# A change to a kernel

A Trainium2 kernel in raw Bass. Each change is traced through the code before it is run; then its result is given, and at the end why.

## The inputs

From the reference program:

~~~python
D_MODEL = 2048
BATCH = 1
SEQ = 256
DEPTH = 2
MIX_WIDTH = D_MODEL
A_HEAD_DIM = 64
A_WIDTH = 3 * D_MODEL // 8
A_Q_HEADS = A_WIDTH // A_HEAD_DIM
A_KV_HEADS = A_Q_HEADS // 3
A_GROUP = A_Q_HEADS // A_KV_HEADS
A_KV_WIDTH = A_KV_HEADS * A_HEAD_DIM
WINDOW = 128
ATTN_BLOCK = 128
ROPE_THETA = 500000.0
ROT_DIM = A_HEAD_DIM // 4
B_WIDTH = D_MODEL // 4
B_CONV_WIDTH = 31
C_HEAD_DIM = 128
C_HEADS = (MIX_WIDTH - A_WIDTH - B_WIDTH) // C_HEAD_DIM
C_WIDTH = C_HEADS * C_HEAD_DIM
C_CONV_WIDTH = 4
CHUNK = 64
EPS = 1e-6
MAX_POS_OFFSET = 4096
COL_SPLITS = (A_WIDTH, A_KV_WIDTH, A_KV_WIDTH, A_WIDTH,
              2 * B_WIDTH, B_WIDTH,
              3 * C_WIDTH, C_HEADS, C_HEADS, C_WIDTH)
IN_COLS = sum(COL_SPLITS)
HEAD_V = 128
N_HEADS_TOTAL = D_MODEL // HEAD_V
DIFF_HEADS = N_HEADS_TOTAL // 2
GLA_HEADS = N_HEADS_TOTAL // 4
RET_HEADS = N_HEADS_TOTAL - DIFF_HEADS - GLA_HEADS
DIFF_QK = HEAD_V // 2
GLA_DK = HEAD_V // 2
GLA_DV = HEAD_V
GLA_TAU = 16.0
def setup_inputs(seed=0):
    out = dict(first_inputs(seed))
    for name, value in second_inputs(seed + 1).items():
        if name != "x":
            out[name + "_2"] = value
    return out
def setup_inputs(seed=0):
    import zlib
    import numpy as np
    out = dict(_drawn_inputs(seed))
    spreads = {}
    factors = {'q_norm_w': 8.0,
     'k_norm_w': 8.0,
     'sinks': 18.779,
     'b_conv_b': 3.23,
     'b_ln_w': 6.011,
     'b_ln_b': 6.714,
     'b_pw_b': 3.665,
     'c_onorm_w': 3.172,
     'gla_gate_b_2': 4.125,
     'head_gain_2': 3.266,
     'ln2_g_2': 3.252,
     'conv_b_2': 3.287,
     'final_g_2': 8.457}
    for name, (base, spread) in spreads.items():
        noise = np.random.default_rng([zlib.crc32(name.encode()), seed]).standard_normal(out[name].shape)
        drawn = base * np.exp(spread * noise) if base else spread * noise
        out[name] = __import__('jax').numpy.asarray(drawn.astype(out[name].dtype))
    for name, factor in factors.items():
        out[name] = (out[name] * factor).astype(out[name].dtype)
    return out
~~~

## The kernel

This version passes the check below. Parts that the changes do not touch are left out, as marked.

~~~python
from contextlib import ExitStack
import math
import numpy as np
import concourse.bass as bass
from concourse import mybir
F32 = mybir.dt.float32
F32R = mybir.dt.float32r
I32 = mybir.dt.int32
ACT = mybir.ActivationFunctionType
ALU = mybir.AluOpType
AX = mybir.AxisListType
MUL, ADD, SUB, MAX, MIN, GE = ALU.mult, ALU.add, ALU.subtract, ALU.max, ALU.min, ALU.is_ge
D, T, IN1, IN2, DFF = 2048, 256, 6668, 6176, 5632
NEG = -1.0e30
LEVELS = (1, 2, 4, 8, 16, 32, 64)
NRAW, NW = 3, 4
KP = 2
def shape_constants():
    f = np.float32
    j = np.arange(128)[:, None]
    i = np.arange(128)[None, :]
    c1 = [np.eye(128), (j <= i) * 1.0, np.where(i >= j, 0.0, NEG)]
# ... lines 23 to 44 left out
    cos = np.tile(np.cos(ang.astype(np.float64)), (4, 1))
    sin = np.tile(np.sin(ang.astype(np.float64)), (4, 1))
# ... lines 47 to 62 left out
    def __init__(self, sem, names):
        self.sem, self.names = sem, names
        self.place = {n: i + 1 for i, n in enumerate(names)}
        self.count = 0
        assert len(self.place) == len(names)
    def __call__(self, name):
        assert self.names[self.count] == name, (name, self.names[self.count])
        self.count += 1
        return self.sem, 1
    def at(self, name):
        return self.sem, self.place[name]
class Count:
    def __init__(self, sem):
        self.sem = sem
    def __call__(self):
        return self.sem, 1
    def at(self, n):
        return self.sem, n + 1
class Chunk:
    def __init__(self, index, phase, l, name, width, kp, tiles):
        self.index, self.phase, self.l, self.name = index, phase, l, name
        self.width, self.kp, self.tiles = width, kp, tiles
        self.end = tiles[-1][0]
class Engine:
    def __init__(self):
        self.evacs, self.gens, self.flags = [], [], set()
    def pump(self):
        for lst in (self.evacs, self.gens):
            for g in list(lst):
                if next(g, "end") == "end":
                    lst.remove(g)
    def until(self, *names):
        while not self.flags.issuperset(names):
            yield
def walk(e, chunks):
    def product(ch):
        for n in range(len(ch.tiles)):
            need = e.needs(ch, n)
            while need not in e.flags:
                e.pump()
            e.tile(ch, n)
            if ch.phase in ("1o", "2o") and ch.name == 3 and n in (2, 4, 6):
                e.flags.add(f"free{n // 2 - 1}")
            if n < len(ch.tiles) - 1:
                e.pump()
# ... lines 108 to 121 left out
    def enter(r):
        e.flags.intersection_update({f"{n}{c}" for n in ("free", f"h{r}") for c in range(4)} | {"prm", "set up"})
# ... lines 124 to 180 left out
MERGED = {"1o": [k for _, t in MERGE1 for k in t], "2o": [k for _, t in MERGE2 for k in t]}
ROUND = {"1o": 0, "2o": 2}
def plan_of(a):
    plan, chunks = [], {}
    def add(phase, l, name, mat, segs, kts, row0=0, order=None):
        width = sum(s[1] for s in segs)
        kp = kts if kts * width <= KP * 512 else KP
        tiles = []
        for k in order or range(0, kts, kp):
            tiles.append((len(plan), k))
            plan.append((mat, segs, width, row0 + k, kp))
        chunks[phase, l, name] = Chunk(len(chunks), phase, l, name, width, kp, tiles)
# ... lines 193 to 210 left out
def program(nc, a, out):
    with ExitStack() as ctx:
        def sb(name, shape, dt=F32):
            return ctx.enter_context(nc.sbuf_tensor(name, shape, dt))
        def sem(name):
            return ctx.enter_context(nc.semaphore(name))
        def steps(name, names):
            return Steps(sem(name), names)
        def count(name):
            return Count(sem(name))
        T, A, V, G, Y = nc.tensor, nc.scalar, nc.vector, nc.gpsimd, nc.sync
        X = sb("X", [128, 2, D])
        Ah = sb("Ah", [128, 16, 256], F32R)
        Al = sb("Al", [128, 16, 256], F32R)
        RAW = sb("RAW", [128, NRAW, KP * 512])
        WH = sb("WH", [128, NW, KP * 512], F32R)
        WL = sb("WL", [128, NW, KP * 512], F32R)
        GT = sb("GT", [128, 16, 256])
        AR = sb("AR", [128, 16896])
        SM = sb("SM", [128, 768])
        with nc.sbuf_tensor("Zh", [128, 8, 256], F32R) as Zh, nc.sbuf_tensor("Zl", [128, 8, 256], F32R) as Zl:
            pass
        ZA = sb("ZA", [128, 4096])
        ONES = sb("ONES", [128, 128])
        C1 = sb("C1", [128, 1544])
        PRM = sb("PRM", [128, 1258])
        PB = sb("PB", [128, 864])
        PS = ctx.enter_context(nc.psum_tensor("PS", [128, 8, 512], F32))
        scr = nc.dram_tensor("bias_scratch", [8, 128, 512], F32, kind="Internal")
        lt_scr = nc.dram_tensor("lt_scratch", [48, 32, 32], F32, kind="Internal")
        base_scr = nc.dram_tensor("base_scratch", [48, 32, 32], F32, kind="Internal")
        ident = C1[:, 0:128]
        UINC = C1[:, 128:256]
        MINC = C1[:, 256:384]
        MS = [C1[:, 384 + 128 * n:512 + 128 * n] for n in range(7)]
        MATT = C1[:, 1280:1536]
        MCAU = C1[:, 1408:1536]
        INVF = C1[:, 1536:1544]
        EPS = SM[:, 766:767]
        def ar(o, *shape, of=AR):
            n = int(np.prod(shape))
            v = of[:, o:o + n]
            if len(shape) == 2:
                v = v.rearrange("p (a b) -> p a b", b=shape[1])
            elif len(shape) == 3:
                v = v.rearrange("p (a b c) -> p a b c", b=shape[1], c=shape[2])
            return v
        def za(o, *shape):
            return ar(o, *shape, of=ZA)
        def flat(v):
            return v.rearrange("p a b -> p (a b)")
        def two(v):
            return v.rearrange("p (a b) -> p a b", b=256)
        def by128(v):
            return v.rearrange("p (a b) -> p a b", b=128)
        def bank(b, n=512):
            return PS[:, b, 0:n]
        def prow(s):
            return PS[:, 2 * s:2 * s + 2, :].rearrange("p b n -> p (b n)")
        def ptile(s, c):
            return PS[:, 2 * s + c // 2, 256 * (c % 2):256 * (c % 2) + 256]
        plan, chunks = plan_of(a)
        in_order = sorted(chunks.values(), key=lambda ch: ch.index)
        def raw_view(j):
            n = plan[j][4] * plan[j][2]
            return RAW[:, j % NRAW, 0:n] if plan[j][4] == KP else SM[:, 240:240 + n]
# ... lines 277 to 294 left out
        LL = range(2)
        R4, R3, R2 = range(4), range(3), range(2)
# ... lines 297 to 301 left out
        def per_layer(names):
            return [f"{l}.{n}" for l in LL for n in names]
# ... lines 304 to 320 left out
                    ed += [] if name == "uba" else [name + ".g"]
        e_act, e_pe, e_dve = steps("leave1_act", per_layer(ea)), steps("leave1_pe", per_layer(ep)), steps("leave1_dve", per_layer(ed))
        narrow_names = ["1.0", "1.1", "2.0", "2.1"]
        n_act = steps("narrow_act", [f"{p}.{n}" for p in narrow_names for n in ("copy", "out0", "out1")])
        n_pe = steps("narrow_pe", narrow_names)
        ca = ["bexp", "nea", "zab", "zexp", "ul", "edt0", "ext0", "edt1", "ext1", "edt2", "ext2", "nsq0"]
        cp_ = ["gs", "dm0", "dm1", "dm2"]
        cd = ["z", "b1", "beta", "u", "c0", "c1", "ur", "cu", "ce", "sp", "g", "gc", "xg"]
        for g in R3:
            cd += [f"dt{g}0", f"dt{g}1", f"xt{g}0", f"dt{g}2", f"dt{g}3", f"xt{g}1"]
        for r in range(6):
            cp_ += [f"nsum{r}"]
            ca += ([f"nsq{r + 1}"] if r < 5 else []) + [f"nln{r}", f"nrs{r}"]
            cd += [f"nq{r}"]
        cp_ += [f"kbm{g}" for g in R3]
        cd += [f"kb{g}" for g in R3]
        for g in R3:
            cp_ += [f"kk{g}", f"kq{g}"]
            cd += [f"lt{g}", f"it{g}"]
        cp_ += [f"crs{g}" for g in R3]
        cd += [n for g in R3 for n in (f"lx{g}", f"xi{g}")]
        cp_ += [f"ta{g}" for g in R3] + [f"ia5{g}" for g in R3] + [f"it5{g}" for g in R3] + [f"tb{g}" for g in R3]
        cp_ += [f"ia6{g}" for g in R3] + [f"iu6{g}" for g in R3]
        ca += [f"tm{g}" for g in R3] + [f"aa5{g}" for g in R3] + [f"ttm{g}" for g in R3] + [f"aa6{g}" for g in R3]
        cd += [f"im5{g}" for g in R3] + [f"iv6{g}" for g in R3]
# ... lines 346 to 348 left out
        c_act, c_pe, c_dve = steps("c_act", per_layer(ca)), steps("c_pe", per_layer(cp_)), steps("c_dve", per_layer(cd))
# ... lines 350 to 402 left out
        PLACES = 42
        LAST = [8 * p + (17, 17, 17, 15)[p] for p in R4]
# ... lines 405 to 431 left out
        QW, KW, SK, ALG, DTB, LAMP, RDL = [], [], [], [], [], [], []
        rowloads = []
        def row(lst, src, n):
            o = sum(r[2] for r in rowloads)
            rowloads.append((o, src, n))
            lst.append(PB[:, o:o + n])
# ... lines 438 to 451 left out
        ROPE = PB[:, 832:864]
        SINT, COST = ROPE[:, 0:16], ROPE[:, 16:32]
        POS = SM[:, 760:762]
        col, prm_rows = {}, []
        def add_rows(key, src2d):
            col[key] = sum(r.shape[0] for r in prm_rows)
            prm_rows.append(src2d)
        def chan(v):
            return v.rearrange("(c p) -> c p", p=128)
# ... lines 461 to 476 left out
        STAGE = 10752
        def P(key, c=0, n=1):
            return PRM[:, col[key] + c:col[key] + c + n]
        GAIN = [("norm", 0), ("norm", 1), ("ln1", 0), ("ln2", 0), ("ln1", 1), ("ln2", 1)]
        JUNK, NARROW = ar(12288, 512), ar(10240, 256)
        SS = SM[:, 64:72].rearrange("p (t c) -> p t c", t=2)
        RSTD = SM[:, 72:74]
        HOT, RB = AR[0:32, 4096:4608], AR[0:32, 4608:4616]
        BIASROW = [AR[:, 5120 + 512 * h:5632 + 512 * h] for h in range(8)]
        lam0 = [0.8 - 0.6 * math.exp(-0.3 * l) for l in LL]
        Q = ar(0, 18, 256)
        TM, UU = ar(0, 12, 128), ar(1536, 12, 128)
        DT, LT, RV = ar(4608, 12, 128), ar(6144, 12, 128), ar(6144, 12, 128)
        XT, LX = ar(7680, 6, 128), ar(8448, 6, 128)
        KB, AA, TTM = ar(9216, 6, 256), ar(9216, 12, 128), ar(10752, 12, 128)
        NS = [ar(10752 + 512 * i, 512) for i in R3]
        QK, QT, SQT = ar(12288, 2, 1024), ar(14336, 10, 256), ar(14336, 2, 1024)
        PW = ar(4608, 4, 512)
        RT = [ar(16384 + 128 * i, 128).rearrange("p (h d) -> p h d", d=8) for i in R4]
        SBUFS = [ar(12288 + 512 * i, 512) for i in R4]
        OA = ar(0, 6, 256)
        OB = [ar(9216, 512), ar(0, 512)]
        OSQ = [ar(9728, 512), ar(512, 512)]
        TMP, TMF, ACC, HB, TB = za(0, 2, 512), za(0, 1024), za(1024, 4, 256), za(2048, 4, 256), za(2048, 4, 256)
        VV = za(3584, 2, 256)
        LOWER = SM[:, 560:688]
        BASE, BTMP = ZA[0:48, 3072:4096].rearrange("p (c i) -> p c i", i=32), SM[0:48, 272:528]
        BA = SM[:, 80:104].rearrange("p (t n) -> p t n", t=2)
        def tn(o):
            return SM[:, o:o + 12].rearrange("p (t n) -> p t n", t=2)
        BETA, Z, GG, GC = tn(104), tn(116), tn(128), tn(184)
        Zf, Gf, Ef, Uf, Cf = [SM[:, o:o + 12] for o in (116, 128, 140, 152, 164)]
        NEA, XG = SM[:, 176:182], SM[:, 196:202]
        KSS = SM[:, 208:240]
        AM = [SM[:, 240 + 8 * i:242 + 8 * i] for i in R4]
        AES = [SM[:, 242 + 8 * i:244 + 8 * i] for i in R4]
        ARS = [SM[:, 244 + 8 * i:246 + 8 * i] for i in R4]
# ... lines 514 to 516 left out
        RQK, RVV, GV = za(1024, 4, 256), za(2048, 2, 512), za(3072, 2, 512)
        DQ, DV, GQ, GK = ar(0, 8, 256), ar(2048, 2, 1024), ar(4096, 2, 256), ar(4608, 2, 256)
        LA, EE, QKE, GQK = ar(5120, 2, 2, 256), ar(6144, 2, 512), [ar(7168 + 1024 * d, 2, 512) for d in R2], ar(4096, 2, 512)
        SPZ = [[ar(6144 + 1024 * k + 512 * d, 512) for k in R4] for d in R2]
        AT, W2, MB, BI = ar(9216, 4, 2, 256), ar(11264, 2304), ar(13568, 896), ar(4096, 8, 384)
        GA = SM[:, 0:64].rearrange("p (t n) -> p t n", t=2)
        GAT, GW = ar(14464, 2, 256), ar(14976, 2, 256)
        GO, GSQ = [ar(14464 + 1024 * g, 512) for g in R2], [ar(14976 + 1024 * g, 512) for g in R2]
        LM, NL = SM[:, 106:108], SM[:, 104:105]
        DD, E1, E2 = ar(11264, 4, 384), ar(12800, 384), ar(13184, 384)
        R0, RP, RN = ar(13568, 384), ar(13952, 384), ar(14336, 384)
        CO, SI, RO = ar(14720, 256), ar(14976, 256), ar(15232, 128)
        CT, TP, RO_, RSQ = ar(15360, 2, 512), ar(15360, 2, 512), ar(16384, 512), ar(12800, 512)
        LG, RZ, RE, RU, RC = [SM[:, 112 + 8 * i:120 + 8 * i] for i in range(5)]
        SC = [ar(7168 + 2048 * i, 2, 512) for i in R2]
        PT = [ar(8192 + 2048 * i, 2, 512) for i in R2]
        MX = [[SM[:, 160 + 16 * i + 8 * q:162 + 16 * i + 8 * q] for q in R2] for i in R2]
        RS = [[SM[:, 164 + 16 * i + 8 * q:166 + 16 * i + 8 * q] for q in R2] for i in R2]
        CV = [ar(6144, 4, 256), ar(7168, 4, 256)]
        TH = [ar(8192, 2, 256), ar(8704, 2, 256)]
        UT = [ar(9216, 2, 512), ar(10240, 2, 512)]
        FG, XN = ar(4096, D), ar(0, 2, D)
        def head(b, e):
            return PS[:, b, 128 * e:128 * e + 128]
        def pair_of(g, p):
            return 2 * g + p // 2, p % 2
        def x_at(ch):
            return x_added.at(sum(1 for o in in_order if o.index < ch.index and o.phase in ("1o", "2o", "dn")))
# ... lines 545 to 563 left out
        def merged_at(tag, l, k):
            return 8 * (ROUND[tag] + l) + MERGED[tag].index(k)
        ROUND_OF = {"1": lambda l: l, "2": lambda l: 2 + 2 * l, "up": lambda l: 3 + 2 * l}
        FIRST = {"1": C1CH[0][0], "2": C2CH[0][0], "up": 0}
        def needs(ch, n):
            k = ch.tiles[n][1]
            if FIRST.get(ch.phase, None) == ch.name:
                return f"h{ROUND_OF[ch.phase](ch.l)}{k // 4}"
            return f"m{k}" if ch.phase in ("1o", "2o") and ch.name == 0 else ""
        def round_of(ch):
            return ROUND_OF[ch.phase](ch.l)
        last_h = {0: ("1", 0, C1CH[-1][0]), 1: ("1", 1, C1CH[-1][0]), 2: ("2", 0, C2CH[-1][0]), 4: ("2", 1, C2CH[-1][0]),
                  3: ("up", 0, 21), 5: ("up", 1, 21)}
        before = {1: chunks["1o", 0, 3], 2: chunks["1o", 1, 3], 3: chunks["2o", 0, 3], 4: chunks["up", 0, 21], 5: chunks["2o", 1, 3]}
        prm_parts, at = [[], []], 0
# ... lines 579 to 588 left out
        def gt_index(r, c, q):
            return 8 * r + (4 * q + c if r == 0 else 2 * c + q)
        def pe_program():
            e = Engine()
            def tr(o, i, n=128):
                return T.transpose(o, i, ident[0:n, 0:n])
            def mm(o, lhs, rhs, start=True, stop=True):
                return T.matmul(o, lhs, rhs, start=start, stop=stop, skip_group_check=True)
# ... lines 597 to 629 left out
            def add_x(ch):
                pass
            def boot():
                T.wait_ge(ident_in, 16)
                T.wait_ge(prm0_in, 16 * prm0_loads)
                tr(PS[:, 4, 0:128], AR[:, STAGE:STAGE + 128]).then_inc(*u_pe("prm0"))
            def turn_x(c, q, b):
                for k in R2:
                    for t in R2:
                        o = 512 * c + 256 * q + 128 * k
                        ins = tr(PS[:, b, 256 * k + 128 * t:256 * k + 128 * t + 128], X[:, t, o:o + 128])
                ins.then_inc(*p_tr())
# ... lines 642 to 687 left out
            def leave_turn(ch, act_steps, pe_steps, done):
                l, n, s = ch.l, ch.name, ch.index % 2
                yield
                T.wait_ge(*act_steps.at(f"{l}.{n}.sc1"))
                for c in R4:
                    for t in R2:
                        ins = tr(ptile(s, c)[:, 128 * t:128 * t + 128], TMP[:, t, 128 * c:128 * c + 128])
                ins.then_inc(*pe_steps(f"{l}.{n}.tr"))
                yield
                if l == 0:
                    yield from e.until("prm")
                e.flags.add(done)
            def leave_narrow(ch, n):
                s, key = ch.index % 2, f"{ch.phase}.{ch.l}"
                yield
                T.wait_ge(*n_act.at(key + ".copy"))
                for k in R2:
                    ins = tr(PS[:, 2 * s + k, 256:256 + n], NARROW[0:n, 128 * k:128 * k + 128], n)
                ins.then_inc(*n_pe(key))
                yield
                e.flags.add(ch.name)
            def leave_first(ch):
                if ch.name == "ba":
                    return (yield from leave_narrow(ch, 12))
                if ch.name in ("qa0", "qa1"):
                    e.flags.add(ch.name)
                    return
                if ch.name == "va":
                    e.flags.add("va")
                yield from leave_turn(ch, e_act, e_pe, "va.z" if ch.name == "va" else ch.name)
            def leave_second(ch):
                if ch.name == "ga":
                    return (yield from leave_narrow(ch, 32))
                if ch.name in ("gv", "rv", "dv0", "dv1"):
                    e.flags.add(ch.name)
                    return
                yield from leave_turn(ch, s_act, s_pe, ch.name)
            def merged(tag, l):
                for name, tiles in MERGE1 if tag == "1o" else MERGE2:
                    yield from e.until(name)
                    e.flags.update(f"m{k}" for k in tiles)
                    yield
                e.flags.add("merged")
            def mixer_b(l):
                def m(s):
                    return f"{l}.{s}"
# ... lines 734 to 770 left out
            def mixer_c(l):
                def m(s):
                    return f"{l}.{s}"
# ... lines 774 to 778 left out
                for t in R2:
                    mm(PS[:, 4, 8 * t:8 * t + 6], UINC, GG[:, t, :])
                mm(PS[:, 4, 16:22], ONES[:, :], GG[:, 0, :]).then_inc(*c_pe(m("gs")))
                yield
                for g in R3:
# ... lines 784 to 787 left out
                        ins = mm(head((5, 6, 4)[g], p), GG[:, t, hh:hh + 1].broadcast_to([128, 128]), UINC)
                    ins.then_inc(*c_pe(m(f"dm{g}")))
                    if g > 0:
                        yield
                yield
                yield from e.until("qkv0", "qkv1", "qkv2")
                yield
                yield
                yield
                for r in range(6):
                    T.wait_ge(*c_act.at(m(f"nsq{r}")))
                    if r >= 3:
                        T.wait_ge(*c_act.at(m(f"nln{r - 3}")))
                    else:
                        T.wait_ge(*c_dve.at(m("xt21")))
                    mm(bank(4 + r % 3), ONES[:, :], NS[r % 3]).then_inc(*c_pe(m(f"nsum{r}")))
                    yield
                for g in R3:
                    T.wait_ge(*c_act.at(m(f"nln{3 + g}")))
                    for p in R4:
                        hh, t = pair_of(g, p)
                        ins = mm(head(4 + g, p), BETA[:, t, hh:hh + 1].broadcast_to([128, 128]), ident)
                    ins.then_inc(*c_pe(m(f"kbm{g}")))
                    yield
                for g in R3:
                    b, b2 = ((4, 5), (6, 4), (5, 6))[g]
                    if g == 0:
                        T.wait_ge(*c_dve.at(m("kb2")))
                    elif g == 2:
                        T.wait_ge(*c_dve.at(m("it0")))
                    for p in R4:
# ... lines 819 to 902 left out
                for g in range(4):
                    if g > 0:
                        T.wait_ge(*c_act.at(m(f"hs{g - 1}")))
                        mm(bank(3 + g), ONES[:, :], OSQ[(g - 1) % 2]).then_inc(*c_pe(m(f"hm{g - 1}")))
                    if g < 3:
                        for p in R2:
# ... lines 909 to 915 left out
            def mixer_a(l):
                def m(s):
                    return f"{l}.{s}"
# ... lines 919 to 943 left out
                for i in range(15):
                    if i == 3:
                        yield from e.until("va")
                    if i < 12:
                        t, h0 = items[i]
                        W = 128 + 128 * t
# ... lines 950 to 961 left out
                    if 0 <= i - 2 < 12:
                        t, h0 = items[i - 2]
                        W = 128 + 128 * t
# ... lines 965 to 972 left out
                    if 0 <= i - 3 < 12:
                        t, h0 = items[i - 3]
                        W = 128 + 128 * t
# ... lines 976 to 993 left out
                def m(s):
                    return f"{l}.{s}"
# ... lines 996 to 1014 left out
                def scores(q, k, tiles, names):
                    for i in R2:
                        at = slice(64 * i, 64 * i + 64)
                        for c in R2:
                            for t, (jt, it) in enumerate(tiles):
                                o = 256 * c + 128 * t
                                ins = mm(PS[:, names[2] + i, o:o + 128], k[at, c, 128 * jt:128 * jt + 128], q[at, c, 128 * it:128 * it + 128])
                        ins.then_inc(*g_pe(m(names[i])))
# ... lines 1023 to 1063 left out
                def m(s):
                    return f"{l}.{s}"
# ... lines 1066 to 1114 left out
                def m(s):
                    return f"{l}.{s}"
# ... lines 1117 to 1163 left out
            def close():
                pass
# ... lines 1166 to 1169 left out
        def act_program():
# ... lines 1171 to 1173 left out
            def split(upto):
                while taken[0] < min(upto, len(plan)):
                    j = taken[0]
                    n = plan[j][4] * plan[j][2]
                    A.wait_ge(*raw_at[j])
                    if j >= NW:
                        A.wait_ge(*w_used.at(j - NW))
                    act(WH[:, j % NW, 0:n], raw_view(j), ACT.Copy).then_inc(*w_hi())
                    taken[0] += 1
            def tile(ch, n):
                split(ch.tiles[n][0] + NW)
            def add_x(ch):
                pass
            def boot():
                A.dma_start(C1[:, 0:128], a["c1"][:, 0:128]).then_inc(ident_in, 16)
                for dst, src in prm_parts[0]:
                    A.dma_start(dst, src).then_inc(prm0_in, 16)
# ... lines 1191 to 1239 left out
            def scaled(dst, ch, sems, names, o=0, n=512):
                A.wait_ge(*w_used.at(ch.end))
                A.wait_ge(*p_rs.at(2 * round_of(ch) + 1))
                for t in R2:
                    act(dst[:, t, 0:n], PS[:, 2 * (ch.index % 2) + t, o:o + n], ACT.Copy, scale=RSTD[:, t:t + 1]).then_inc(*sems(names[t]))
            def leave_narrow(ch, n, dst):
                s, key = ch.index % 2, f"{ch.phase}.{ch.l}"
                A.wait_ge(*w_used.at(ch.end))
                A.wait_ge(*p_rs.at(2 * round_of(ch) + 1))
                act(NARROW[0:n, 0:256], PS[0:n, 2 * s, 0:256], ACT.Copy).then_inc(*n_act(key + ".copy"))
                yield
                yield
                A.wait_ge(*n_pe.at(key))
                for t in R2:
                    act(dst[:, t, 0:n], PS[:, 2 * s + t, 256:256 + n], ACT.Copy, scale=RSTD[:, t:t + 1]).then_inc(*n_act(f"{key}.out{t}"))
                e.flags.add(ch.name)
            def leave_first(ch):
# ... lines 1257 to 1284 left out
                if n in conv4 + conv2:
# ... lines 1286 to 1290 left out
                    A.wait_ge(*e_dve.at(f"{k}.d3{w - 1}"))
                    act(TMF[:, 0:256 * w], flat(Q[:, q0:q0 + w, :]), ACT.Tanh).then_inc(*e_act(k + ".th"))
                    if w == 2:
                        A.wait_ge(*p_lo.at(8 * l + 7))
                        act(flat(GT[:, 10:12, :]), prow(s)[:, 512:1024], ACT.Tanh, scale=0.5).then_inc(*e_act(k + ".zt"))
                elif n == "uba":
                    act(flat(HB), prow(s), ACT.Copy).then_inc(*e_act(k + ".cp"))
                elif n == "ubg":
                    act(TMF, prow(s), ACT.Tanh, scale=0.5).then_inc(*e_act(k + ".th"))
                else:
                    t0, w, o = {"va": (4, 2, 512), "za0": (0, 4, 0), "zc": (12, 4, 0), "zb": (6, 4, 0)}[n]
                    A.wait_ge(*p_lo.at(8 * l + 7))
                    act(flat(GT[:, t0:t0 + w, :]), prow(s)[:, o:o + 256 * w], ACT.Tanh, scale=0.5).then_inc(*e_act(k + ".th"))
                e.flags.add("va.z" if n == "va" else n)
            def leave_second(ch):
# ... lines 1306 to 1322 left out
                if n == "gqk":
                    act(flat(GQ), prow(s)[:, 0:512], ACT.Copy, scale=0.125).then_inc(*s_act(k + ".q"))
                    act(flat(GK), prow(s)[:, 512:1024], ACT.Copy).then_inc(*s_act(k + ".k"))
                elif n in ("gr", "rg"):
                    t0 = 8 if n == "gr" else 12
                    A.wait_ge(*p_lo.at(8 * round_of(ch) + 7))
                    act(flat(GT[:, t0:t0 + 4, :]), prow(s), ACT.Tanh, scale=0.5).then_inc(*s_act(k + ".th"))
                else:
                    i = 4 * int(n[2]) if n[0] == "d" else 0
                    A.wait_ge(*p_lo.at(8 * round_of(ch) + 7))
                    dst = {"dq": DQ[:, i:i + 4, :], "dk": GT[:, i:i + 4, :], "rq": RQK}[n[0:2]]
                    act(flat(dst), prow(s), ACT.Copy).then_inc(*s_act(k + ".cp"))
                e.flags.add(n)
            def merged(tag, l):
# ... lines 1337 to 1351 left out
            def mixer_b(l):
                def m(s):
                    return f"{l}.{s}"
# ... lines 1355 to 1363 left out
                A.wait_ge(*b_dve.at(m("cen")))
                act(TB, ACC, ACT.Square).then_inc(*b_act(m("sq")))
                yield
                yield
                A.wait_ge(*b_pe.at(m("var")))
                act(TB[:, 0, :], bank(7, 256), ACT.Ln, bias=EPS, scale=1.0 / 512).then_inc(*b_act(m("vln")))
                A.wait_ge(*b_act.at(m("vln")))
                act(TB[:, 0, :], TB[:, 0, :], ACT.Exp, scale=-0.5).then_inc(*b_act(m("vrs")))
                yield
                yield
                A.wait_ge(*b_dve.at(m("nrm")))
                for c in R4:
                    act(ACC[:, c, :], ACC[:, c, :], ACT.Identity, bias=P(("blb", l), c), scale=P(("blw", l), c)).then_inc(*b_act(m(f"af{c}")))
                A.wait_ge(*b_act.at(m("af3")))
                act(TB, ACC, ACT.Tanh, scale=0.5).then_inc(*b_act(m("th")))
# ... lines 1379 to 1393 left out
            def mixer_c(l):
                def m(s):
                    return f"{l}.{s}"
                yield from e.until("set up", "ba")
                A.wait_ge(*n_act.at(f"1.{l}.out1"))
                act(BETA, BA[:, :, 0:6], ACT.Exp, scale=-1.0).then_inc(*c_act(m("bexp")))
                if l == 0:
                    A.wait_ge(const_in, 16 * const_loads)
                act(NEA, ALG[l], ACT.Exp).then_inc(*c_act(m("nea")))
                A.wait_ge(*c_dve.at(m("z")))
                act(Ef, Zf, ACT.Abs).then_inc(*c_act(m("zab")))
                A.wait_ge(*c_act.at(m("zab")))
                act(Ef, Ef, ACT.Exp, scale=-1.0).then_inc(*c_act(m("zexp")))
                yield
                A.wait_ge(*c_dve.at(m("c1")))
                act(Ef, Uf, ACT.Ln).then_inc(*c_act(m("ul")))
                yield
                yield
                yield
                yield
                for g in R3:
                    A.wait_ge(*c_dve.at(m(f"xt{g}1")))
                    act(DT[:, 4 * g:4 * g + 4, :], DT[:, 4 * g:4 * g + 4, :], ACT.Exp).then_inc(*c_act(m(f"edt{g}")))
                    act(XT[:, 2 * g:2 * g + 2, :], XT[:, 2 * g:2 * g + 2, :], ACT.Exp).then_inc(*c_act(m(f"ext{g}")))
                    if g > 0:
                        yield
                yield from e.until("qkv0", "qkv1", "qkv2")
                yield
                yield
                def squares(r):
                    A.wait_ge(*e_dve.at(m(f"qkv{(2 * r + 1) // 4}.si")))
                    if r >= 3:
                        A.wait_ge(*c_dve.at(m(f"nq{r - 3}")))
                    act(NS[r % 3], flat(Q[:, 2 * r:2 * r + 2, :]), ACT.Square).then_inc(*c_act(m(f"nsq{r}")))
                squares(0)
                yield
                for r in range(6):
                    if r < 5:
                        squares(r + 1)
                    A.wait_ge(*c_pe.at(m(f"nsum{r}")))
                    act(NS[r % 3], bank(4 + r % 3), ACT.Ln, bias=EPS).then_inc(*c_act(m(f"nln{r}")))
                    A.wait_ge(*c_act.at(m(f"nln{r}")))
                    act(NS[r % 3], NS[r % 3], ACT.Exp, scale=-0.5).then_inc(*c_act(m(f"nrs{r}")))
                    yield
                for _ in range(15 + 9):
                    yield
                for g in R3:
                    A.wait_ge(*c_pe.at(m(f"ta{g}")))
                    act(flat(TM[:, 4 * g:4 * g + 4, :]), bank(4 + g), ACT.Copy).then_inc(*c_act(m(f"tm{g}")))
                yield
                for g in R3:
                    A.wait_ge(*c_pe.at(m(f"ia5{g}")))
                    act(flat(AA[:, 4 * g:4 * g + 4, :]), bank(4 + g), ACT.Copy).then_inc(*c_act(m(f"aa5{g}")))
                yield
                yield
                for g in R3:
                    A.wait_ge(*c_pe.at(m(f"tb{g}")))
                    act(flat(TTM[:, 4 * g:4 * g + 4, :]), bank(4 + g), ACT.Copy).then_inc(*c_act(m(f"ttm{g}")))
                yield
                for g in R3:
# ... lines 1454 to 1469 left out
                for g in range(4):
                    if g > 0:
                        A.wait_ge(*c_pe.at(m(f"hm{g - 1}")))
                        act(OSQ[(g - 1) % 2], bank(3 + g), ACT.Ln, bias=EPS, scale=1.0 / 128).then_inc(*c_act(m(f"hl{g - 1}")))
                        A.wait_ge(*c_act.at(m(f"hl{g - 1}")))
                        act(OSQ[(g - 1) % 2], OSQ[(g - 1) % 2], ACT.Exp, scale=-0.5).then_inc(*c_act(m(f"hr{g - 1}")))
                    if g < 3:
                        A.wait_ge(*c_pe.at(m(f"o{g}")))
# ... lines 1478 to 1480 left out
                        A.wait_ge(*c_act.at(m(f"ho{g}")))
                        act(OSQ[g % 2], OB[g % 2], ACT.Square).then_inc(*c_act(m(f"hs{g}")))
                    yield
                e.flags.add("c")
            def mixer_a(l):
                def m(s):
                    return f"{l}.{s}"
                yield from e.until("qa0", "qa1")
                A.wait_ge(*e_act.at(m("qa1.1")))
                for t in R2:
                    act(SQT[:, t, :], QK[:, t, :], ACT.Square).then_inc(*a_act(m(f"sq{t}")))
                yield
                yield
                A.wait_ge(*a_dve.at(m("ss1")))
                act(KSS, KSS, ACT.Ln, bias=EPS, scale=1.0 / 64).then_inc(*a_act(m("ln")))
                A.wait_ge(*a_act.at(m("ln")))
                act(KSS, KSS, ACT.Exp, scale=-0.5).then_inc(*a_act(m("rs")))
                for _ in range(9):
                    yield
                for c2 in range(5):
                    A.wait_ge(*a_pe.at(m(f"qt{c2}")))
                    act(flat(QT[:, 2 * c2:2 * c2 + 2, :]), bank(7), ACT.Copy).then_inc(*a_act(m(f"qc{c2}")))
                    yield
                e.flags.add("qt")
                yield from e.until("c")
                for i in range(15):
                    if i == 3:
                        yield from e.until("va")
                    if i < 12:
# ... lines 1510 to 1517 left out
                        for e_ in R2:
                            act(AES[b][:, e_:e_ + 1], sk[:, e_:e_ + 1], ACT.Exp, bias=AM[b][:, e_:e_ + 1]).then_inc(*a_act(m(f"x{'ab'[e_]}{i}")))
                    if 0 <= i - 2 < 12:
                        W = 128 + 128 * items[i - 2][0]
# ... lines 1522 to 1527 left out
            def gla(l):
                def m(s):
                    return f"{l}.{s}"
                A.wait_ge(*g_dve.at(m("l3")))
                act(LM, LM, ACT.Exp).then_inc(*g_act(m("le")))
                yield from e.until("ga")
                yield
                yield
                for d in R2:
# ... lines 1537 to 1539 left out
                    A.wait_ge(*g_act.at(m(f"za{d}")))
                    act(x, x, ACT.Exp, scale=-1.0).then_inc(*g_act(m(f"ze{d}")))
                yield
                for d in R2:
                    _, x, u, _ = SPZ[d]
                    A.wait_ge(*g_dve.at(m(f"zd{d}")))
                    act(x, u, ACT.Ln).then_inc(*g_act(m(f"zl{d}")))
                for _ in range(5):
                    yield
                yield from e.until("gqk")
                yield
                for i in range(26):
                    for d in R2:
                        n, k = divmod(i - d, 3)
                        if 0 <= n < 8 and k == 1:
                            A.wait_ge(*g_pe.at(m(f"cs{d}{n}")))
                            if n > 0:
                                A.wait_ge(*g_dve.at(m(f"qk{d}{n - 1}")))
                            act(EE[:, d, :], bank(4 + 2 * d), ACT.Exp).then_inc(*g_act(m(f"ex{d}{n}")))
                    yield
                e.flags.add("levels")
                yield
                for g in R2:
                    A.wait_ge(*g_pe.at(m(f"go{g}")))
                    act(GO[g], bank(4 + g), ACT.Copy).then_inc(*g_act(m(f"gh{g}")))
                    A.wait_ge(*g_act.at(m(f"gh{g}")))
                    act(GSQ[g], GO[g], ACT.Square).then_inc(*g_act(m(f"gs{g}")))
                yield
                yield from e.until("gr")
                for g in R2:
                    A.wait_ge(*g_pe.at(m(f"gm{g}")))
                    act(GSQ[g], bank(4 + g), ACT.Ln, bias=EPS, scale=1.0 / 128).then_inc(*g_act(m(f"gl{g}")))
                    A.wait_ge(*g_act.at(m(f"gl{g}")))
                    act(GSQ[g], GSQ[g], ACT.Exp, scale=-0.5).then_inc(*g_act(m(f"gr{g}")))
                yield
                e.flags.add("gla")
            def diff(l):
                def m(s):
                    return f"{l}.{s}"
                yield from e.until("gla", "dq0", "dk0")
                for t in range(PLACES):
# ... lines 1581 to 1597 left out
                    for p in R4:
                        o, sq = PT[p % 2][:, 0, :], PT[p % 2][:, 1, :]
                        if t == 8 * p + 14:
                            A.wait_ge(*d_pe.at(m(f"pv{p}")))
                            act(o, bank(5), ACT.Copy).then_inc(*d_act(m(f"oh{p}")))
                            A.wait_ge(*d_act.at(m(f"oh{p}")))
                            act(sq, o, ACT.Square).then_inc(*d_act(m(f"os{p}")))
                        elif t == LAST[p] + 1:
                            A.wait_ge(*d_pe.at(m(f"om{p}")))
                            act(sq, bank(5), ACT.Ln, bias=EPS, scale=1.0 / 128).then_inc(*d_act(m(f"ol{p}")))
                            A.wait_ge(*d_act.at(m(f"ol{p}")))
                            act(sq, sq, ACT.Exp, scale=-0.5).then_inc(*d_act(m(f"or{p}")))
                    yield
                    if t in (28, 41):
                        e.flags.add(f"diff{t // 41}")
            def ret(l):
                def m(s):
                    return f"{l}.{s}"
# ... lines 1616 to 1679 left out
            def close():
                pass
# ... lines 1682 to 1685 left out
        def dve_program():
# ... lines 1687 to 1690 left out
            def tile(ch, n):
                upto = min(ch.tiles[n][0] + NW, len(plan))
                while taken[0] < upto:
                    j = taken[0]
                    w = plan[j][4] * plan[j][2]
                    V.wait_ge(*w_hi.at(j))
                    tt(WL[:, j % NW, 0:w], raw_view(j), WH[:, j % NW, 0:w].bitcast(F32), SUB).then_inc(*w_lo())
                    taken[0] += 1
            def add_x(ch):
                c = ch.name if ch.phase in ("1o", "2o") else ch.name[1]
                xs = X[:, :, 512 * c:512 * c + 512]
                V.wait_ge(*w_used.at(ch.end))
                if added[0] >= 4:
                    V.wait_ge(*x_added.at(added[0] - 4))
                s = ch.index % 2
                tt(xs, PS[:, 2 * s:2 * s + 2, :], xs, ADD).then_inc(*x_added())
                added[0] += 1
            def boot():
                V.memset(EPS, 1e-6).then_inc(*u_dve("eps"))
                V.memset(ONES[:, :], 1.0).then_inc(*u_dve("ones"))
                V.wait_ge(*u_pe.at("prm0"))
                cp(PRM[:, 0:128], PS[:, 4, 0:128]).then_inc(*u_dve("prm0"))
            def sum_squares(r):
                V.wait_ge(*p_sq.at(8 * r + 7))
                red(RSTD, SS, AX.X, ADD).then_inc(*p_sum())
            def gain_x(r, c, q, b):
                k0 = 4 * c + 2 * q
                assert gained[0] == gt_index(r, c, q)
                V.wait_ge(*p_tr.at(gained[0]))
                if r == 0:
                    V.wait_ge(*u_dve.at("prm0"))
                gain = P(GAIN[r], k0, 2).unsqueeze(2).broadcast_to([128, 2, 256])
                tt(GT[:, k0:k0 + 2, :], two(PS[:, b, :]), gain, MUL).then_inc(*p_gt())
                gained[0] += 1
# ... lines 1725 to 1750 left out
            def set_up():
# ... lines 1752 to 1787 left out
                V.wait_ge(*u_act.at("abs"))
                ts(ab, ab, -1.0, float(np.float32(math.pi / 2)), MUL, ADD).then_inc(*u_dve("ab"))
                yield
                for h in range(8):
# ... lines 1792 to 1795 left out
            def leave_narrow(ch):
                yield
                yield
                e.flags.add(ch.name)
            def gate(ch, t0, n, o, act_steps, dve_steps, th, name):
                l, s = ch.l, ch.index % 2
                gt = flat(GT[:, t0:t0 + n, :])
                V.wait_ge(*act_steps.at(f"{l}.{th}"))
                stt(gt, gt, 1.0, prow(s)[:, o:o + 256 * n], ADD, MUL).then_inc(*dve_steps(f"{l}.{name}"))
            def leave_first(ch):
                l, n, s = ch.l, ch.name, ch.index % 2
# ... lines 1807 to 1818 left out
                if n in conv4 + conv2:
# ... lines 1820 to 1829 left out
                    V.wait_ge(*e_act.at(k + ".th"))
                    stt(q, TMF[:, 0:256 * w], 1.0, q, ADD, MUL).then_inc(*e_dve(k + ".si"))
                    if w == 2:
                        gate(ch, 10, 2, 512, e_act, e_dve, n + ".zt", n + ".zg")
                elif n == "ubg":
                    V.wait_ge(*e_act.at(k + ".th"))
                    stt(flat(HB), TMF, 1.0, flat(HB), ADD, MUL).then_inc(*e_dve(k + ".g"))
                elif n != "uba":
                    t0, w, o = {"va": (4, 2, 512), "za0": (0, 4, 0), "zc": (12, 4, 0), "zb": (6, 4, 0)}[n]
                    gate(ch, t0, w, o, e_act, e_dve, n + ".th", n + ".g")
                e.flags.add("va.z" if n == "va" else n)
            def leave_second(ch):
                l, n = ch.l, ch.name
                if n == "ga":
                    return (yield from leave_narrow(ch))
                if n in ("gv", "rv", "dv0", "dv1"):
                    e.flags.add(n)
                    return
                yield
                yield
                if n in ("gr", "rg"):
                    gate(ch, 8 if n == "gr" else 12, 4, 0, s_act, s_dve, n + ".th", n + ".g")
                e.flags.add(n)
            def merged(tag, l):
                for name, tiles in MERGE1 if tag == "1o" else MERGE2:
                    yield from e.until(name)
                    for k in tiles:
                        V.wait_ge(*m_hi.at(merged_at(tag, l, k)))
                        tt(Al[:, k:k + 2, :], GT[:, k:k + 2, :], Ah[:, k:k + 2, :].bitcast(F32), SUB).then_inc(*m_lo())
                    e.flags.update(f"m{k}" for k in tiles)
                    yield
                e.flags.add("merged")
            def mixer_b(l):
                def m(s):
                    return f"{l}.{s}"
# ... lines 1865 to 1892 left out
                V.wait_ge(*b_act.at(m("th")))
                stt(flat(ACC), flat(TB), 1.0, flat(ACC), ADD, MUL).then_inc(*b_dve(m("si")))
                yield
                yield from e.until("c")
# ... lines 1897 to 1906 left out
            def mixer_c(l):
                def m(s):
                    return f"{l}.{s}"
# ... lines 1910 to 1931 left out
                V.wait_ge(*c_dve.at(m("ce")))
                stt(Gf, Zf, 0.0, Cf, MAX, ADD).then_inc(*c_dve(m("sp")))
                V.wait_ge(*c_dve.at(m("sp")))
                stt(GG, GG, -1.0, NEA.unsqueeze(1).broadcast_to([128, 2, 6]), MUL, MUL).then_inc(*c_dve(m("g")))
                yield
                V.wait_ge(*c_pe.at(m("gs")))
# ... lines 1938 to 1944 left out
                for g in R3:
                    V.wait_ge(*c_pe.at(m(f"dm{g}")))
                    for p in R4:
                        hh, t = pair_of(g, p)
                        ps = head((5, 6, 4)[g], p)
                        stt(DT[:, 4 * g + p, :], ps, GC[:, t, hh:hh + 1], MINC, SUB, ADD).then_inc(*c_dve(m(f"dt{g}{p}")))
                        if t == 1:
                            ts(XT[:, hh, :], ps, XG[:, hh:hh + 1], None, ADD).then_inc(*c_dve(m(f"xt{g}{p // 2}")))
                    if g > 0:
                        yield
                yield
                yield from e.until("qkv0", "qkv1", "qkv2")
                yield
                yield
                yield
                for r in range(6):
                    q = flat(Q[:, 2 * r:2 * r + 2, :])
                    V.wait_ge(*c_act.at(m(f"nrs{r}")))
                    stt(q, q, float(np.float32(128 ** -0.5)) if r < 3 else 1.0, NS[r % 3], MUL, MUL).then_inc(*c_dve(m(f"nq{r}")))
                    yield
                for g in R3:
                    V.wait_ge(*c_pe.at(m(f"kbm{g}")))
                    V.wait_ge(*c_dve.at(m(f"nq{3 + g}")))
                    tt(flat(KB[:, 2 * g:2 * g + 2, :]), flat(Q[:, 6 + 2 * g:8 + 2 * g, :]), bank(4 + g), MUL).then_inc(*c_dve(m(f"kb{g}")))
                    yield
                for g in R3:
                    b, b2 = ((4, 5), (6, 4), (5, 6))[g]
                    dt = DT[:, 4 * g:4 * g + 4, :]
                    V.wait_ge(*c_act.at(m(f"ext{g}")))
                    V.wait_ge(*c_pe.at(m(f"kk{g}")))
                    stt(LT[:, 4 * g:4 * g + 4, :], by128(bank(b)), -1.0, dt, MUL, MUL).then_inc(*c_dve(m(f"lt{g}")))
                    V.wait_ge(*c_pe.at(m(f"kq{g}")))
                    V.wait_ge(*c_dve.at(m(f"lt{g}")))
                    tt(dt, by128(bank(b2)), dt, MUL).then_inc(*c_dve(m(f"it{g}")))
                    yield
# ... lines 1980 to 2017 left out
                for g in range(4):
                    if g > 0:
# ... lines 2020 to 2023 left out
                        for i in R2:
                            gt = GT[:, 8 + 2 * g + i, :]
                            stt(gt, o[:, 256 * i:256 * i + 256], P(("on", l)), gt, MUL, MUL).then_inc(*c_dve(m(f"hg{i}{g - 1}")))
                    yield
                e.flags.add("c")
            def mixer_a(l):
                def m(s):
                    return f"{l}.{s}"
# ... lines 2032 to 2071 left out
                for i in range(15):
                    if i == 3:
                        yield from e.until("va")
                    if i < 12:
# ... lines 2076 to 2080 left out
                        V.wait_ge(*a_pe.at(m(f"s{i}")))
                        stt(s3, pv, 0.125, mask, MUL, ADD).then_inc(*a_dve(m(f"sb{i}")))
                        V.wait_ge(*a_dve.at(m(f"sb{i}")))
                        red(AM[b], s3, AX.X, MAX).then_inc(*a_dve(m(f"mx{i}")))
# ... lines 2085 to 2110 left out
            def gla(l):
                def m(s):
                    return f"{l}.{s}"
                LP = LAMP[l].rearrange("p (a b) -> p a b", b=64)
# ... lines 2115 to 2127 left out
                V.wait_ge(*g_pe.at(m("gat")))
                cp(flat(GAT[0:16, :, :]), PS[0:16, 4, :]).then_inc(*g_dve(m("gatc")))
                yield
                yield
# ... lines 2132 to 2206 left out
                def m(s):
                    return f"{l}.{s}"
# ... lines 2209 to 2250 left out
                def m(s):
                    return f"{l}.{s}"
# ... lines 2253 to 2336 left out
            def close():
                V.wait_ge(gain_in, 16)
                V.wait_ge(*p_rs.at(13))
                for c in R2:
                    V.wait_ge(*x_added.at(added[0] - 3 + 2 * c))
                    for t in R2:
                        o = slice(1024 * c, 1024 * c + 1024)
                        stt(XN[:, t, o], X[:, t, o], RSTD[:, t:t + 1], FG[:, o], MUL, MUL).then_inc(*normed())
# ... lines 2345 to 2358 left out
            def narrow(phase, l, name):
                j = chunks[phase, l, name].end
                mat, segs, width, row, kp = plan[j]
                src = mat[128 * row:128 * (row + kp), segs[0][0]:segs[0][0] + width].rearrange("(k p) n -> p k n", p=128)
                G.dma_start(raw_view(j).rearrange("p (k n) -> p k n", k=kp), src).then_inc(narrow_in, 16)
            def base(l):
                def m(s):
                    return f"{l}.{s}"
# ... lines 2367 to 2439 left out
        def _(eng):
            pe_program()
        @block.scalar
        def _(eng):
            act_program()
        @block.vector
        def _(eng):
            dve_program()
        @block.gpsimd
        def _(eng):
            pool_program()
        @block.sync
        def _(eng):
            sp_program()
_INS = ["x", "positions", "norm_w", "w_in", "q_norm_w", "k_norm_w", "sinks", "b_conv_w", "b_conv_b", "b_ln_w",
# ... lines 2455 to 2457 left out
def kernel(**inputs):
# ... lines 2459 to 2462 left out
    for name, arr in list(((n, inputs[n]) for n in _INS)) + list(shape_constants().items()):
        arr = np.ascontiguousarray(arr)
        arrays[f"in_{name}"] = arr
        aps[name] = nc.dram_tensor(f"in_{name}", arr.shape, mybir.dt.from_np(arr.dtype), kind="ExternalInput").ap()
    out = nc.dram_tensor("out_0", (1, T, D), F32, kind="ExternalOutput").ap()
# ... lines 2468 to 2471 left out
~~~

## The check

Each version is built for the chip and then run in the instruction-level simulator with its race detector on. The run must end, and the outputs must be finite and agree with the reference within bounds. A version can fail by a data race, a semaphore race, a deadlock, NaN or inf, wrong values, a read of memory that it has not written, or a refusal by the build. The simulator fills memory that was never written with NaN and refuses most reads of bytes that still belong to an earlier tile.

## Change 1, to the kernel above

~~~diff
--- before.py
+++ after.py
@@ -330,7 +330,7 @@
             cd += [f"dt{g}0", f"dt{g}1", f"xt{g}0", f"dt{g}2", f"dt{g}3", f"xt{g}1"]
         for r in range(6):
             cp_ += [f"nsum{r}"]
-            ca += ([f"nsq{r + 1}"] if r < 5 else []) + [f"nln{r}", f"nrs{r}"]
+            ca += ([f"nsq{r + 1}"] if r < 5 else []) + ([f"nln{r // 2}", f"nrs{r // 2}"] if r % 2 else [])
             cd += [f"nq{r}"]
         cp_ += [f"kbm{g}" for g in R3]
         cd += [f"kb{g}" for g in R3]
@@ -489,7 +489,9 @@
         DT, LT, RV = ar(4608, 12, 128), ar(6144, 12, 128), ar(6144, 12, 128)
         XT, LX = ar(7680, 6, 128), ar(8448, 6, 128)
         KB, AA, TTM = ar(9216, 6, 256), ar(9216, 12, 128), ar(10752, 12, 128)
-        NS = [ar(10752 + 512 * i, 512) for i in R3]
+        NS2 = [ar(9216 + 1024 * i, 1024) for i in (0, 1, 0)]
+        NS = [NS2[r // 2][:, 512 * o:512 * o + 512] for r, o in enumerate((0, 1, 1, 0, 0, 1))]
+        NB = (4, 5, 6, 5, 4, 5)
         QK, QT, SQT = ar(12288, 2, 1024), ar(14336, 10, 256), ar(14336, 2, 1024)
         PW = ar(4608, 4, 512)
         RT = [ar(16384 + 128 * i, 128).rearrange("p (h d) -> p h d", d=8) for i in R4]
@@ -797,13 +799,14 @@
                 for r in range(6):
                     T.wait_ge(*c_act.at(m(f"nsq{r}")))
                     if r >= 3:
-                        T.wait_ge(*c_act.at(m(f"nln{r - 3}")))
+                        T.wait_ge(*c_act.at(m(f"nln{(r - 3) // 2}")))
                     else:
                         T.wait_ge(*c_dve.at(m("xt21")))
-                    mm(bank(4 + r % 3), ONES[:, :], NS[r % 3]).then_inc(*c_pe(m(f"nsum{r}")))
-                    yield
+                    mm(bank(NB[r]), ONES[:, :], NS[r]).then_inc(*c_pe(m(f"nsum{r}")))
+                    yield
+                yield
                 for g in R3:
-                    T.wait_ge(*c_act.at(m(f"nln{3 + g}")))
+                    T.wait_ge(*c_act.at(m("nln2")))
                     for p in R4:
                         hh, t = pair_of(g, p)
                         ins = mm(head(4 + g, p), BETA[:, t, hh:hh + 1].broadcast_to([128, 128]), ident)
@@ -1422,19 +1425,22 @@
                 yield
                 def squares(r):
                     A.wait_ge(*e_dve.at(m(f"qkv{(2 * r + 1) // 4}.si")))
-                    if r >= 3:
-                        A.wait_ge(*c_dve.at(m(f"nq{r - 3}")))
-                    act(NS[r % 3], flat(Q[:, 2 * r:2 * r + 2, :]), ACT.Square).then_inc(*c_act(m(f"nsq{r}")))
+                    if r >= 4:
+                        A.wait_ge(*c_dve.at(m(f"nq{r - 4}")))
+                    act(NS[r], flat(Q[:, 2 * r:2 * r + 2, :]), ACT.Square).then_inc(*c_act(m(f"nsq{r}")))
                 squares(0)
                 yield
                 for r in range(6):
                     if r < 5:
                         squares(r + 1)
-                    A.wait_ge(*c_pe.at(m(f"nsum{r}")))
-                    act(NS[r % 3], bank(4 + r % 3), ACT.Ln, bias=EPS).then_inc(*c_act(m(f"nln{r}")))
-                    A.wait_ge(*c_act.at(m(f"nln{r}")))
-                    act(NS[r % 3], NS[r % 3], ACT.Exp, scale=-0.5).then_inc(*c_act(m(f"nrs{r}")))
-                    yield
+                    if r % 2:
+                        p, b0 = r // 2, 5 if r == 3 else 4
+                        A.wait_ge(*c_pe.at(m(f"nsum{r}")))
+                        act(NS2[p], PS[:, b0:b0 + 2, :].rearrange("p b n -> p (b n)"), ACT.Ln, bias=EPS).then_inc(*c_act(m(f"nln{p}")))
+                        A.wait_ge(*c_act.at(m(f"nln{p}")))
+                        act(NS2[p], NS2[p], ACT.Exp, scale=-0.5).then_inc(*c_act(m(f"nrs{p}")))
+                    yield
+                yield
                 for _ in range(15 + 9):
                     yield
                 for g in R3:
@@ -1957,14 +1963,15 @@
                 yield
                 yield
                 yield
+                yield
                 for r in range(6):
                     q = flat(Q[:, 2 * r:2 * r + 2, :])
-                    V.wait_ge(*c_act.at(m(f"nrs{r}")))
-                    stt(q, q, float(np.float32(128 ** -0.5)) if r < 3 else 1.0, NS[r % 3], MUL, MUL).then_inc(*c_dve(m(f"nq{r}")))
+                    V.wait_ge(*c_act.at(m(f"nrs{r // 2}")))
+                    stt(q, q, float(np.float32(128 ** -0.5)) if r < 3 else 1.0, NS[r], MUL, MUL).then_inc(*c_dve(m(f"nq{r}")))
                     yield
                 for g in R3:
                     V.wait_ge(*c_pe.at(m(f"kbm{g}")))
-                    V.wait_ge(*c_dve.at(m(f"nq{3 + g}")))
+                    V.wait_ge(*c_dve.at(m("nq5")))
                     tt(flat(KB[:, 2 * g:2 * g + 2, :]), flat(Q[:, 6 + 2 * g:8 + 2 * g, :]), bank(4 + g), MUL).then_inc(*c_dve(m(f"kb{g}")))
                     yield
                 for g in R3:
~~~

### Trace

**Step 1. The hunks in order.**
- H1, `ca`: `nln`/`nrs` drop from six each to three each, named at odd r. Semaphore c_act.
- H2, buffers: `NS` moves from AR 10752..12288 to pairs `NS2` at AR 9216 and 10240. New table `NB = (4, 5, 6, 5, 4, 5)`.
- H3, PE: `nsum{r}` writes bank `NB[r]` and waits on `nln{(r - 3) // 2}`. One more `yield`. `kbm` waits on `nln2`.
- H4, ACT: squares from r = 4 wait on `nq{r - 4}`. One Ln and one Exp per pair, 1024 wide over two banks. One more `yield`.
- H5, DVE: one more `yield` before the loop. `nq{r}` waits on `nrs{r // 2}`. `kb{g}` waits on `nq5`.

**Step 2. Does the ACT step order match the list?** `Steps.__call__` asserts each name.
- The list after nsq0: r0 nsq1; r1 nsq2, nln0, nrs0; r2 nsq3; r3 nsq4, nln1, nrs1; r4 nsq5; r5 nln2, nrs2.
- The code emits `squares(0)`, then at each r `squares(r + 1)` if r < 5, then the pair if `r % 2`. This is the same sequence.
- `p = r // 2` gives 0, 1, 2. Lookups by name (`nln0`, `nln1`, `nln2`, `nrs0..2`) all exist. The c_pe and c_dve lists keep their names and order.

**Step 3. Does each bank land in the half its reader expects?** The halves from `(0, 1, 1, 0, 0, 1)`:
- r0 9216, r1 9728; r2 10752, r3 10240; r4 9216, r5 9728.
- Pair 0 reads banks 4, 5: low half from bank 4 (r0), high from bank 5 (r1).
- Pair 1 has `b0 = 5` and reads banks 5, 6: low half from bank 5 is r3 at 10240, high from bank 6 is r2 at 10752. The reversed halves agree with `NB[2] = 6`, `NB[3] = 5`.
- Pair 2 reads banks 4, 5: r4 and r5. Every `nq{r}` therefore gets its own statistic, and the scale test `r < 3` is still per r.

**Step 4. PSUM reuse.**
- nsum0, 1, 2 go to banks 4, 5, 6 after `xt21`, the last DVE read of the `dm` banks in c_dve order.
- nsum3 rewrites bank 5 after nln0, which read banks 4 and 5.
- nsum4 rewrites bank 4 and waits on nln((4-3)//2) = nln0.
- nsum5 rewrites bank 5 and waits on nln1, the reader of banks 5 and 6.
- While nln0 reads 4, 5 the PE can be writing, of banks 4 to 6, only bank 6, since nsum3 is held by nln0. While nln1 reads 5, 6, of the norm's matmuls only nsum4 in bank 4 can run. nln2 waits on nsum5, and PE's next write here, `kbm0`, waits on nln2.
- nln1 waits on nsum3 alone though it also reads nsum2's bank. The Trainium skill's tensor engine page has matmuls starting and completing in program order, so nsum3's increment covers nsum2. No bank is shared at once.

**Step 5. SBUF hazards inside the norm.**
- nln0 overwrites NS[0] and NS[1] in place of the squares. It waits on nsum1, so nsum0 and nsum1 have read them. nln1 waits on nsum3 (NS[2], NS[3] read); nln2 on nsum5.
- squares(2) and squares(3) go to 10752 and 10240, a fresh pair: no NS reuse wait is needed, and dropping the old nq0 wait at r = 3 loses nothing.
- squares(4) rewrites 9216, last read by nq0: it waits on nq0. squares(5) rewrites 9728: it waits on nq1. nq0 itself waited on nrs0, so the ACT write before is complete too.
- nln2 writes 9216..10240 after both of those waits on the same queue, and nq0/nq1 are its only earlier DVE readers.

**Step 6. Could the moved waits form a cycle?** Pump slots after the `until("qkv0", ...)`:
- PE: nsum r at 3+r; `kbm0` at 10 after the added yield.
- ACT: nsq0 at 2; squares(r+1) at 3+r; nrs0 at 4, nrs1 at 6, nrs2 at 8.
- DVE: nq r at 4+r; `kb0` at 10.
- ACT slot 4 needs nsum1 (PE slot 4), which needs nsq1 (ACT slot 3). DVE slot 4 needs nrs0 at ACT slot 4.
- Middle: ACT slot 6 needs nq0 (DVE 4), then nsum3 (PE 6), which needs nln0 (ACT 4) and nsq3 (ACT 5). ACT slot 7 needs nq1 (DVE 5).
- Last: nsum5 in PE slot 8 needs nln1 (ACT 6) and nsq5 (ACT 7); nrs2 is in ACT 8 and nq4 in DVE 8.
- No wait points to a later slot. All three engines gain exactly one slot, so the later tail of the mixer stays aligned.

**Step 7. Who else owns AR 9216..10752 in this stretch?**
- `KB` is exactly 9216..10752. kb0 writes 9216..9728 (NS[4]), kb1 9728..10240 (NS[5]), kb2 10240..10752 (NS[3]). With the old per-g wait, kb0 would not have covered the NS reads. The new wait on `nq5` covers all of them on the in-order DVE queue, and kbm's wait follows nsum5, so PE's reads are finished. nq4 had waited on nrs2, so ACT's write is finished too.
- `NARROW` is 10240..10496 and overlaps NS[3]. ACT writes it, PE transposes it. ACT's mixer_c begins with `until("set up", "ba")`, and its leave_narrow holds `A.wait_ge(*n_pe.at(key))` before setting "ba". squares(3) comes later on that queue, so this overlap is ordered.
- `LX` ends at 9216 and `BIASROW` ends at 9216. `AA` comes later, behind `ta` and later PE steps that follow `kb2`.
- `UT`, `AT`, `SC`/`PT` and `QKE` are in the later rounds 2 to 5, after both first mixers (rounds 0 and 1).

**Step 8. Layer 1 against layer 0's `OB[0]` (9216) and `OSQ[0]` (9728).** DVE reads `OB` in `hg`. squares(0) of layer 1 waits on layer 1's `qkv0.si`, a DVE step issued after layer 0's mixer on a strict FIFO whose next instruction is drained behind the last. PE's `hm` reads were already waited on by ACT through `hm{g - 1}`. The old wait chain to TTM's range does not need replacing. Parts of set_up, mixer_a and mixer_b that might touch the range are left out, and the verdict does not rest on them.

**Step 9. Operand legality.** ACT reads `[128, 1024]` fp32 from two adjacent banks and writes 1024 contiguous SBUF elements. The PSUM free limit given for ScalarE is 4K, and `prow` already hands ACT two banks. 9216 + 2048 = 11264 stays inside 16896. `kbm` on `nln2` covers bank 6 as well, since nln1 precedes it on ACT.

**Step 10. Weighing.** No printed line leaves an access unordered. The riskiest new access is `kb{g}` writing over the NS pairs, closed by `V.wait_ge(*c_dve.at(m("nq5")))`. Next is NS[3] over `NARROW`, closed by the n_pe wait. The remaining doubt is a left-out user of AR 9216..10752. The forecast is that this version passes.

Verdict before the run: it passes the check (chance of passing: 88 in 100).

### Result

The version passed the check. It also gave the right result on a Trainium2 chip.

## Why change 1 passed

A near version failed with a data race:

~~~text
RaceCondition: Single-core race (core 0)
WRITE(AR) without proper synchronization with prior op READ(AR) which is DVE instruction #246, but this WRITE is only synchronized with DVE instructions through #244.
Prior Instruction I-23176 : DVE TensorScalarPtr wait:S[c_act]>=23 out=[dt.float32@AR_set+2048:[[16896, 128], [1, 512]]] in=[dt.float32@AR_set+2048:[[16896, 128], [1, 512]], 1, dt.float32@AR_set+9216:[[16896, 128], [1, 512]]] op0=AluOpType.mult reverse0=False op1=AluOpType.mult reverse1=False apply_transpose=False is_tensor_scalar_addr=False is_scalar_tensor_tensor=True is_tensor_tensor_scan=False negate_second_output=False  update:S[c_dve]++1
[cut]
~~~

From that version to this one:

~~~diff
--- before.py
+++ after.py
@@ -1972,5 +1972,5 @@
                 for g in R3:
                     V.wait_ge(*c_pe.at(m(f"kbm{g}")))
-                    V.wait_ge(*c_dve.at(m(f"nq{3 + g}")))
+                    V.wait_ge(*c_dve.at(m("nq5")))
                     tt(flat(KB[:, 2 * g:2 * g + 2, :]), flat(Q[:, 6 + 2 * g:8 + 2 * g, :]), bank(4 + g), MUL).then_inc(*c_dve(m(f"kb{g}")))
                     yield
~~~

The easiest place to break is `kb{g}`. Change 1 moves the statistics under `KB`: `KB` fills AR 9216 to 10752, and `NS[4]`, `NS[5]` and `NS[3]` now start at 9216, 9728 and 10240. `kb0` therefore writes exactly the 512 elements of `NS` that `nq4` reads. `V.wait_ge(*c_dve.at(m("nq5")))` keeps it right, since it follows every read of `NS`.

The near version kept `nq{3 + g}`, so `kb0` waited only for `nq3`. Its message names the earlier read: DVE #246, I-23176, output at AR 2048, which is `Q[:, 8:10]`, with an input at AR 9216. Its wait, c_act 23, is `nrs2` in layer 0, so this is `nq4`. The write is cut off; likely it is `kb0`, ordered only through #244. By the printed code `kb1`, waiting for `nq4`, would likewise leave `nq5`'s read of 9728 open (not run).

The rule comes from the message read with the one-line repair, which changes only the wait before the DVE write `kb{g}`: being later in the same DVE queue does not order a write behind an earlier read. In the kernel before the change, `NS` began at 10752, outside `KB`, so the wait on `nq{3 + g}` had only `Q` to protect.

The trace in hindsight. The forecast was right, and step 7 decided it: it laid `KB` over `NS[4]`, `NS[5]`, `NS[3]` and saw that the per-g wait would not cover those reads.

Step 8 is false in "a strict FIFO whose next instruction is drained behind the last". The message, read with the one-line repair, shows a DVE write not ordered behind an earlier DVE read, and the Trainium skill's VectorE page says a next op that is not held starts earlier. What covers layer 0's reads is a semaphore wait on a later DVE step; the message itself counts such a wait as covering DVE instructions "through" a number.

The doubt about left-out users of AR 9216 to 10752 is settled for the simulator's check.

To carry over. When a scratch buffer is moved under another buffer, list each later write to those bytes and check that its semaphore wait reaches the last reader of the old contents, even when reader and writer are on the same VectorE queue.
